# Pacing of the background GLA and SSD state-update work against the foreground matrix products, and the placement of the adaLN weight preloads in it

A Trainium2 kernel in Tile, reviewed for correctness before it was run.

## The reference

~~~python
import jax, jax.numpy as jnp
from jax import lax
import numpy as np
D_MODEL = 2048
BATCH = 1
SEQ = 256
DEPTH = 1
DEC_BATCH = 8
DEC_SEQ = 8
PAST_LEN = 2048
PAGE_SIZE = 128
GLA_HEADS = 4
GLA_DK = D_MODEL // 2 // GLA_HEADS
GLA_DV = D_MODEL // GLA_HEADS
GLA_GATE_RANK = 16
GLA_GATE_TAU = 16.0
GLA_CHUNK = 64
SSD_INNER = 2 * D_MODEL
SSD_HEAD_DIM = 64
SSD_HEADS = SSD_INNER // SSD_HEAD_DIM
SSD_GROUPS = 8
SSD_HPG = SSD_HEADS // SSD_GROUPS
SSD_STATE = 128
SSD_CONV = 4
SSD_CONV_DIM = SSD_INNER + 2 * SSD_GROUPS * SSD_STATE
SSD_CHUNK = 64
D_FF = ((8 * D_MODEL // 3 + 255) // 256) * 256
N_ADA = 6
EPS = 1e-6
SPLIT_SIZES = (GLA_HEADS * GLA_DK, GLA_HEADS * GLA_DK, GLA_HEADS * GLA_DV, GLA_HEADS * GLA_DV,
               GLA_GATE_RANK, SSD_INNER, SSD_CONV_DIM, SSD_HEADS, 2 * D_MODEL)
N_IN = sum(SPLIT_SIZES)
kernel_name = "hybrid_gla_ssd_adaln_decoder_step"
def rms_norm(x):
    xf = x.astype(jnp.float32)
    return (xf * lax.rsqrt(jnp.mean(xf * xf, axis=-1, keepdims=True) + EPS)).astype(x.dtype)
def _chunk(a, L, n):
    B, T = a.shape[:2]
    a = jnp.pad(a.astype(jnp.float32), [(0, 0), (0, n * L - T)] + [(0, 0)] * (a.ndim - 2))
    return jnp.moveaxis(a.reshape(B, n, L, *a.shape[2:]), 1, 0)
def gla_chunked(q, k, v, log_a, S0):
    B, T, H, _ = q.shape
    L = min(GLA_CHUNK, T)
    n = -(-T // L)
    qc, kc, vc, gc = [jnp.swapaxes(_chunk(a, L, n), 2, 3) for a in (q, k, v, log_a)]
    mask = jnp.tril(jnp.ones((L, L), dtype=bool))
    def step(S, inp):
        qi, ki, vi, gi = inp
        b = jnp.cumsum(gi, axis=2)
        q_ = qi * jnp.exp(b)
        k_ = ki * jnp.exp(-b)
        att = jnp.where(mask, jnp.einsum('bhtk,bhsk->bhts', q_, k_), 0.0)
        o = jnp.einsum('bhtk,bhkv->bhtv', q_, S) + jnp.einsum('bhts,bhsv->bhtv', att, vi)
        bL = b[:, :, -1:, :]
        S = jnp.exp(bL[:, :, 0, :])[..., None] * S + jnp.einsum('bhsk,bhsv->bhkv', ki * jnp.exp(bL - b), vi)
        return S, o
    S, o = lax.scan(step, S0.astype(jnp.float32), (qc, kc, vc, gc))
    o = jnp.moveaxis(jnp.swapaxes(o, 2, 3), 0, 1).reshape(B, n * L, H, GLA_DV)[:, :T]
    return o, S
def ssd_chunked(xh, dt, A, Bm, Cm, h0):
    Bsz, T = xh.shape[:2]
    L = min(SSD_CHUNK, T)
    n = -(-T // L)
    xc, dtc, Bc, Cc = [_chunk(a, L, n) for a in (xh, dt, Bm, Cm)]
    mask = jnp.tril(jnp.ones((L, L), dtype=bool))[None, :, :, None, None]
    def step(h, inp):
        xi, dti, Bi, Ci = inp
        cs = jnp.cumsum(dti * A, axis=1)
        seg = cs[:, :, None] - cs[:, None, :]
        decay = jnp.exp(jnp.where(mask, seg, -jnp.inf))
        cb = jnp.einsum('btgn,bsgn->btsg', Ci, Bi)
        w = cb[..., None] * decay * dti[:, None]
        y = jnp.einsum('btsgh,bsghp->btghp', w, xi)
        y = y + jnp.exp(cs)[..., None] * jnp.einsum('btgn,bghpn->btghp', Ci, h)
        dL = jnp.exp(cs[:, -1:] - cs) * dti
        h = jnp.exp(cs[:, -1])[..., None, None] * h + jnp.einsum('bsgh,bsghp,bsgn->bghpn', dL, xi, Bi)
        return h, y
    h, y = lax.scan(step, h0.astype(jnp.float32), (xc, dtc, Bc, Cc))
    y = jnp.moveaxis(y, 0, 1).reshape(Bsz, n * L, SSD_GROUPS, SSD_HPG, SSD_HEAD_DIM)[:, :T]
    return y, h
def causal_conv(u, buf, w, b):
    T = u.shape[1]
    full = jnp.concatenate([buf.astype(u.dtype), u], axis=1)
    out = b + sum(full[:, i:i + T] * w[i] for i in range(SSD_CONV))
    return out, full[:, -(SSD_CONV - 1):]
def mixer(h, S_gla, h_ssm, conv_buf, w_in, w_gla_gate, b_gla_gate, gla_norm, w_gla_proj,
          conv_w, conv_b, dt_bias, A_log, d_skip, ssd_norm, w_ssd_proj, w_mix_out):
    Bsz, T, _ = h.shape
    dtype = h.dtype
    proj = h @ w_in
    points, acc = [], 0
    for s in SPLIT_SIZES[:-1]:
        acc += s
        points.append(acc)
    q, k, v, r, glr, z, xbc, dt, gates = jnp.split(proj, points, axis=-1)
    q = q.reshape(Bsz, T, GLA_HEADS, GLA_DK) * (GLA_DK ** -0.5)
    k = k.reshape(Bsz, T, GLA_HEADS, GLA_DK)
    v = v.reshape(Bsz, T, GLA_HEADS, GLA_DV)
    log_a = jax.nn.log_sigmoid((glr @ w_gla_gate + b_gla_gate).astype(jnp.float32)) / GLA_GATE_TAU
    o, S_new = gla_chunked(q, k, v, log_a.reshape(Bsz, T, GLA_HEADS, GLA_DK), S_gla)
    o = (rms_norm(o) * gla_norm).reshape(Bsz, T, GLA_HEADS * GLA_DV).astype(dtype) * jax.nn.silu(r)
    y_a = o @ w_gla_proj
    xbc, conv_new = causal_conv(xbc, conv_buf, conv_w, conv_b)
    xbc = jax.nn.silu(xbc)
    xs, Bm, Cm = jnp.split(xbc, [SSD_INNER, SSD_INNER + SSD_GROUPS * SSD_STATE], axis=-1)
    xh = xs.reshape(Bsz, T, SSD_GROUPS, SSD_HPG, SSD_HEAD_DIM)
    Bm = Bm.reshape(Bsz, T, SSD_GROUPS, SSD_STATE)
    Cm = Cm.reshape(Bsz, T, SSD_GROUPS, SSD_STATE)
    dtp = jax.nn.softplus((dt + dt_bias).astype(jnp.float32)).reshape(Bsz, T, SSD_GROUPS, SSD_HPG)
    A = -jnp.exp(A_log.astype(jnp.float32)).reshape(SSD_GROUPS, SSD_HPG)
    y, h_new = ssd_chunked(xh, dtp, A, Bm, Cm,
                           h_ssm.reshape(Bsz, SSD_GROUPS, SSD_HPG, SSD_HEAD_DIM, SSD_STATE))
    y = y + d_skip.reshape(SSD_GROUPS, SSD_HPG)[..., None].astype(jnp.float32) * xh.astype(jnp.float32)
    y = y.reshape(Bsz, T, SSD_INNER) * jax.nn.silu(z.astype(jnp.float32))
    y = rms_norm(y.reshape(Bsz, T, SSD_GROUPS, SSD_INNER // SSD_GROUPS)).reshape(Bsz, T, SSD_INNER)
    y_b = (y * ssd_norm).astype(dtype) @ w_ssd_proj
    g_a, g_b = jnp.split(gates, 2, axis=-1)
    merged = jax.nn.sigmoid(g_a) * y_a + jax.nn.sigmoid(g_b) * y_b
    return (merged @ w_mix_out, S_new,
            h_new.reshape(Bsz, SSD_HEADS, SSD_HEAD_DIM, SSD_STATE), conv_new)
def trunk(x, c, S_gla, h_ssm, conv_buf, params):
    (w_ada, b_ada, w_in, w_gla_gate, b_gla_gate, gla_norm, w_gla_proj, conv_w, conv_b, dt_bias,
     A_log, d_skip, ssd_norm, w_ssd_proj, w_mix_out, w_ffn_in, w_ffn_out, final_norm) = params
    new_gla, new_ssm, new_conv = [], [], []
    for l in range(DEPTH):
        mod = (jax.nn.silu(c) @ w_ada[l] + b_ada[l])[:, None, :]
        sh1, sc1, g1, sh2, sc2, g2 = jnp.split(mod, N_ADA, axis=-1)
        h = rms_norm(x) * (1 + sc1) + sh1
        m, S, hs, cb = mixer(h, S_gla[l], h_ssm[l], conv_buf[l], w_in[l], w_gla_gate[l], b_gla_gate[l],
                             gla_norm[l], w_gla_proj[l], conv_w[l], conv_b[l], dt_bias[l], A_log[l],
                             d_skip[l], ssd_norm[l], w_ssd_proj[l], w_mix_out[l])
        x = x + g1 * m
        h = rms_norm(x) * (1 + sc2) + sh2
        gt, up = jnp.split(h @ w_ffn_in[l], 2, axis=-1)
        x = x + g2 * ((jax.nn.silu(gt) * up) @ w_ffn_out[l])
        new_gla.append(S)
        new_ssm.append(hs)
        new_conv.append(cb)
    y = rms_norm(x) * final_norm
    return y, jnp.stack(new_gla), jnp.stack(new_ssm), jnp.stack(new_conv)
def setup_inputs(seed: int = 0) -> dict:
    key = jax.random.key(seed)
    ks = jax.random.split(key, 32)
    f32 = jnp.float32
    nrm = lambda k, shape, s: jax.random.normal(k, shape, f32) * s
    u = jax.random.uniform(ks[20], (DEPTH, SSD_HEADS), f32)
    dt0 = jnp.exp(u * (jnp.log(0.1) - jnp.log(0.001)) + jnp.log(0.001))
    return {
        "x_prompt": nrm(ks[0], (BATCH, SEQ, D_MODEL), 1.0),
        "x_sample": nrm(ks[1], (DEC_BATCH, DEC_SEQ, D_MODEL), 1.0),
        "c_prompt": nrm(ks[2], (BATCH, D_MODEL), 1.0),
        "c_sample": nrm(ks[3], (DEC_BATCH, D_MODEL), 1.0),
        "state_gla": nrm(ks[4], (DEPTH, DEC_BATCH, GLA_HEADS, GLA_DK, GLA_DV), 0.5),
        "state_ssm": nrm(ks[5], (DEPTH, DEC_BATCH, SSD_HEADS, SSD_HEAD_DIM, SSD_STATE), 0.1),
        "state_conv": nrm(ks[6], (DEPTH, DEC_BATCH, SSD_CONV - 1, SSD_CONV_DIM), 1.0),
        "w_ada": nrm(ks[7], (DEPTH, D_MODEL, N_ADA * D_MODEL), D_MODEL ** -0.5),
        "b_ada": nrm(ks[8], (DEPTH, N_ADA * D_MODEL), 0.02),
        "w_in": nrm(ks[9], (DEPTH, D_MODEL, N_IN), D_MODEL ** -0.5),
        "w_gla_gate": nrm(ks[10], (DEPTH, GLA_GATE_RANK, GLA_HEADS * GLA_DK), GLA_GATE_RANK ** -0.5),
        "b_gla_gate": nrm(ks[11], (DEPTH, GLA_HEADS * GLA_DK), 0.1),
        "gla_norm": 1.0 + nrm(ks[12], (DEPTH, GLA_DV), 0.02),
        "w_gla_proj": nrm(ks[13], (DEPTH, GLA_HEADS * GLA_DV, D_MODEL), (GLA_HEADS * GLA_DV) ** -0.5),
        "conv_w": nrm(ks[14], (DEPTH, SSD_CONV, SSD_CONV_DIM), SSD_CONV ** -0.5),
        "conv_b": nrm(ks[15], (DEPTH, SSD_CONV_DIM), 0.02),
        "dt_bias": dt0 + jnp.log(-jnp.expm1(-dt0)),
        "A_log": jnp.log(jax.random.uniform(ks[16], (DEPTH, SSD_HEADS), f32, 1.0, 16.0)),
        "d_skip": 1.0 + nrm(ks[17], (DEPTH, SSD_HEADS), 0.02),
        "ssd_norm": 1.0 + nrm(ks[18], (DEPTH, SSD_INNER), 0.02),
        "w_ssd_proj": nrm(ks[19], (DEPTH, SSD_INNER, D_MODEL), SSD_INNER ** -0.5),
        "w_mix_out": nrm(ks[21], (DEPTH, D_MODEL, D_MODEL), D_MODEL ** -0.5),
        "w_ffn_in": nrm(ks[22], (DEPTH, D_MODEL, 2 * D_FF), D_MODEL ** -0.5),
        "w_ffn_out": nrm(ks[23], (DEPTH, D_FF, D_MODEL), D_FF ** -0.5),
        "final_norm": 1.0 + nrm(ks[24], (D_MODEL,), 0.02),
    }
def reference(x_prompt, x_sample, c_prompt, c_sample, state_gla, state_ssm, state_conv,
              w_ada, b_ada, w_in, w_gla_gate, b_gla_gate, gla_norm, w_gla_proj, conv_w, conv_b,
              dt_bias, A_log, d_skip, ssd_norm, w_ssd_proj, w_mix_out, w_ffn_in, w_ffn_out, final_norm):
    params = (w_ada, b_ada, w_in, w_gla_gate, b_gla_gate, gla_norm, w_gla_proj, conv_w, conv_b, dt_bias,
              A_log, d_skip, ssd_norm, w_ssd_proj, w_mix_out, w_ffn_in, w_ffn_out, final_norm)
    bp = x_prompt.shape[0]
    zero_gla = jnp.zeros((DEPTH, bp, GLA_HEADS, GLA_DK, GLA_DV), jnp.float32)
    zero_ssm = jnp.zeros((DEPTH, bp, SSD_HEADS, SSD_HEAD_DIM, SSD_STATE), jnp.float32)
    zero_conv = jnp.zeros((DEPTH, bp, SSD_CONV - 1, SSD_CONV_DIM), x_prompt.dtype)
    y_prompt, gla_p, ssm_p, conv_p = trunk(x_prompt, c_prompt, zero_gla, zero_ssm, zero_conv, params)
    y_sample, gla_s, ssm_s, conv_s = trunk(x_sample, c_sample, state_gla, state_ssm, state_conv, params)
    return (y_prompt, y_sample, gla_p, ssm_p, conv_p, gla_s, ssm_s, conv_s)
_first_inputs = setup_inputs
def setup_inputs(seed=0):
    import zlib
    import numpy as np
    out = dict(_first_inputs(seed))
    spreads = {}
    factors = {}
    for name, (base, spread) in spreads.items():
        noise = np.random.default_rng([zlib.crc32(name.encode()), seed]).standard_normal(out[name].shape)
        drawn = base * np.exp(spread * noise) if base else spread * noise
        out[name] = __import__('jax').numpy.asarray(drawn.astype(out[name].dtype))
    for name, factor in factors.items():
        out[name] = (out[name] * factor).astype(out[name].dtype)
    return out
_narrow_inputs = setup_inputs
def setup_inputs(seed=0):
    out = dict(_narrow_inputs(seed))
    wider = {'gla_norm': 11.2, 'd_skip': 12.0, 'ssd_norm': 9.54, 'final_norm': 3.16}
    for name, times in wider.items():
        mean = out[name].mean()
        out[name] = (mean + times * (out[name] - mean)).astype(out[name].dtype)
    return out
_drawn_inputs = setup_inputs
def setup_inputs(seed=0):
    import zlib
    import numpy as np
    out = dict(_drawn_inputs(seed))
    spreads = {}
    factors = {}
    for name, (base, spread) in spreads.items():
        noise = np.random.default_rng([zlib.crc32(name.encode()), seed]).standard_normal(out[name].shape)
        drawn = base * np.exp(spread * noise) if base else spread * noise
        out[name] = __import__('jax').numpy.asarray(drawn.astype(out[name].dtype))
    for name, factor in factors.items():
        out[name] = (out[name] * factor).astype(out[name].dtype)
    return out
~~~

## The kernel before

This version passed the check below.

Parts that the change does not touch are left out, as marked.

~~~python
from contextlib import ExitStack
import numpy as np
import concourse.bass as bass
import concourse.bacc as bacc
import concourse.tile as tile
from concourse import mybir
from concourse.bass_utils import run_bass_kernel_spmd
F32 = mybir.dt.float32
F32R = mybir.dt.float32r
I32 = mybir.dt.int32
AF = mybir.ActivationFunctionType
ALU = mybir.AluOpType
PSUM = bass.MemoryType.PSUM
DRAM = bass.MemoryType.DRAM
D = 2048
NT = 320
NP = 256
NS = 64
KT = 16
EPS = 1e-6
GH = 4
NG = 8
FFC = (8, 8, 6)
ADA_ORDER = [1, 5, 2, 6, 3, 7] + list(range(8, 24))
NQ = 21
N_S = 10
N_ST = 10
N_N = 5
GATE_Q = 1
FLUSH = 2
SPARE = (8, 16)
AHEAD0 = 4
AHEAD = 4
NORM_SLOTS = (2, 5)
S_AHEAD = 2
GLA_ORDER = ("i5", "i7", "p0", "i6", "i8", "p1", "i10", "i9", "p2", "i11")
C_MASK = 0
C_SEL = 448
C_ROW = 512
C_N = 516
E_ONES = 0
E_IDENT = 128
E_BA = 256
E_N = 352
V_GN = 0
V_SN = 4
V_FN = 36
V_DS = 52
V_CB = 84
V_CW = 132
V_N = 324
def hybrid_kernel(tc, ctx, a, o):
    nc = tc.nc
    V, S, G = nc.vector, nc.scalar, nc.gpsimd
    const = ctx.enter_context(tc.tile_pool(name="const", bufs=1))
    stage = ctx.enter_context(tc.tile_pool(name="stage", bufs=2))
    pool = ctx.enter_context(tc.tile_pool(name="pool", bufs=1))
    psum = ctx.enter_context(tc.tile_pool(name="psum", bufs=1, space=PSUM))
    dram = ctx.enter_context(tc.tile_pool(name="dram", bufs=1, space=DRAM))
    ctx.enter_context(tc.manual_schedule(engines={mybir.EngineType.PE}))
    def qtile(dt=F32, name="q"):
        t = pool.tile([128, 4, NT], dt, tag="q", bufs=NQ, name=name)
        return t
    def stile(shape, dt=F32, name="s"):
        t = pool.tile(shape, dt, tag="s", bufs=N_S, name=name)
        return t
    def ntile(shape, dt=F32, name="n"):
        t = pool.tile(shape, dt, tag="n", bufs=N_N, name=name)
        return t
    def mm_ps():
        t = psum.tile([128, 512], F32, tag="mm", bufs=4, name="mm")
        return t
    def ax_ps(name="ax"):
        t = psum.tile([128, 512], F32, tag="ax", bufs=3, name=name)
        return t
    erl = const.tile([128, E_N], F32)
    cst = const.tile([128, C_N], F32)
    vec = const.tile([128, V_N], F32)
# ... lines 79 to 82 left out
    eps_t = const.tile([128, 1], F32)
    one_t = const.tile([128, 1], F32)
    mod = const.tile([128, 96, 9], F32)
# ... lines 86 to 97 left out
    T = Tensor()
# ... lines 99 to 102 left out
    def after(x, y):
        tc.add_manual_dep(x.ins, y.ins.name, mybir.DependencyInfo(mybir.DependencyClass.NoSync, mybir.DependencyReason.DATA),
# ... lines 105 to 128 left out
    def load_raw(src, spare=False):
        if spare:
            raw = pool.tile([128, 1024], F32, tag="q", bufs=NQ, name="araw")
        else:
            raw = stage.tile([128, 1024], F32, tag="raw", bufs=4, name="raw")
# ... lines 134 to 137 left out
    def split_w(raw):
        whi = stage.tile([128, 1024], F32R, tag="whi", bufs=3, name="whi")
        wlo = stage.tile([128, 1024], F32R, tag="wlo", bufs=3, name="wlo")
        return (whi, wlo), split(whi, wlo, raw)
    class Stream:
# ... lines 143 to 152 left out
        def ahead(self, n):
            self.fetch(n)
            while len(self.parts) < min(self.used + n, len(self.plan)):
                i = len(self.parts)
                part, ops = split_w(self.raws[i])
                self.parts.append(part)
                hold = self.hold.pop(0) if self.hold else None
                for x, y in zip(ops, hold or ()):
                    after(x, y)
# ... lines 162 to 166 left out
    STAGES = ((0, (0,)), (0, (1,)), (1, (0, 1)), (2, (0, 1)), (3, (0, 1)))
    COLS = (1, 2, 4, 3, 0)
    def win(i):
        return [("w_in", i, q) for q in range(4)]
    def plan():
        p = []
        for w in GLA_ORDER:
            p += win(int(w[1:])) if w[0] == "i" else [("w_gp", int(w[1:]), n) for n in range(4)]
        for g in range(NG):
            base = 12 + 5 * (g // 2)
# ... lines 177 to 179 left out
            p += win(base + 2 + 2 * (g % 2))
            p += [("w_gp", 3, n) for n in range(4)] if g == 0 else [("w_sp", g - 1, n) for n in range(4)]
        for c in range(4):
            p += win(32 + c)
# ... lines 184 to 195 left out
    c_s = const.tile([128, KT, 32], F32)
# ... lines 197 to 200 left out
    class Ada:
# ... lines 202 to 212 left out
        def load(self, small=False, spare=False):
            if self.units:
                src, c, b0, nb, q = self.units.pop(0)
                if small:
                    raws = []
                    for h in range(4):
                        raw = stile([128, 512], name="araw")
                        now(nc.sync.dma_start(raw, src[:, h * 512:(h + 1) * 512]))
                        raws.append(raw)
                else:
                    raws = [load_raw(src[:, h * 1024:(h + 1) * 1024], spare or c < 8) for h in range(2)]
                self.loaded.append((c, b0, nb, q, raws))
        def preload(self):
            if len(self.units) > 4 and not self.loaded:
                self.load()
        def mm(self):
            self.flush()
            self.unit()
        def unit(self):
# ... lines 232 to 234 left out
            if q == 0:
                t = psum.tile([128, 512], F32, tag="ad", bufs=1, name="ad")
# ... lines 237 to 240 left out
            for j in range(m):
                T.matmul(self.ps[32 * (j % 4):32 * (j % 4) + 32, :w], c_s[:, m * q + j, :],
                         raws[j // n][:, (j % n) * w:(j % n) * w + w], start=q == 0 and j < 4,
                         stop=q == nb - 1 and j >= m - 4, tile_position=(0, 32 * (j % 4)))
            if q == nb - 1:
                part = stile([128, 512], name="adap")
                S.copy(part[:, :w], self.ps[:, :w])
                self.parts.append((c, b0, nb, part))
        def flush(self):
            while self.parts:
# ... lines 251 to 257 left out
                src = pool.tile([128, nb, 9], F32, tag="ada", bufs=1, name="strips")
                V.tensor_reduce(out=src, in_=p2[:, 0:128 * nb].rearrange("p (a j m) -> p a m j", j=4, m=32)[:, :, 0:9],
                                axis=mybir.AxisListType.X, op=ALU.add)
                if c // 4 in (1, 4):
                    x = V.scalar_tensor_tensor(out=dst, in0=src, scalar=1.0, in1=bias, op0=ALU.add, op1=ALU.add)
                else:
                    x = tt(V, dst, src, bias, ALU.add)
                if self.hold:
# ... lines 266 to 269 left out
        def busy(self):
            return bool(self.units or self.loaded)
    ada = Ada()
    def block(ps, wh, wl, xh, xl, start, stop):
        T.matmul(ps, wh, xh, start=start, stop=False)
        T.matmul(ps, wh, xl, start=False, stop=False)
        T.matmul(ps, wl, xh, start=False, stop=stop)
    def quad_mm(pss, name, xq, first, last, evac, n_ada, apart, later):
        xh, xl = xq
        if n_ada:
            ada.load()
        for h in range(2):
            wh, wl = stream.take(name + (h,))
            for mb in range(4):
                for k2 in range(2):
                    kk = 2 * h + k2
                    c = k2 * 512 + mb * 128
                    block(pss[mb][:, :NT], wh[:, c:c + 128], wl[:, c:c + 128],
                          xh[:, kk], xl[:, kk], first and kk == 0, last and kk == 3)
                if mb == 0:
                    stream.ahead(1 if apart and last and h == 1 else S_AHEAD)
                if h == 0 and mb == 1 and later is not None:
                    later()
                if last and h == 1 and evac is not None:
                    evac(mb, pss)
                bg.tick()
        if n_ada:
            ada.mm()
    quad_no = [0]
    ada_every = [0]
    def gemm(names, quads, evac, apart=False):
        pss = [mm_ps() for _ in range(4)]
        n = len(names)
        for q in range(n):
            quad_no[0] += 1
            xq = quads(q) if callable(quads) else quads[q]
            quad_mm(pss, names[q], xq, q == 0, q == n - 1, evac,
                    1 if ada_every[0] and len(ada.units) > 4 and quad_no[0] % ada_every[0] == 0 and not ada.loaded else 0, apart,
                    (lambda: quads(q + 1)) if callable(quads) and q + 1 < n else None)
    def rstd_from(accs, n):
        ps = ax_ps("sum")
# ... lines 311 to 316 left out
    TOK = ((0, 0), (128, 0), (192, 64))
# ... lines 318 to 321 left out
    def rstd_rows(ps, n):
        v = const.tile([128, 3], F32, name="v")
# ... lines 324 to 331 left out
    def sq_acc(acc, src, first, eng):
        if first:
            act(acc, src, AF.Square)
        else:
            s = ntile([128, NT], name="sq")
            act(s, src, AF.Square)
# ... lines 338 to 348 left out
    dt_tok = const.tile([128, 3, 64], F32)
    cs_tok = const.tile([128, 3, 64], F32)
    nd_tok = const.tile([128, 64], F32)
    dL_tok = const.tile([128, 2, 64], F32)
    dtL_tok = const.tile([64, 64], F32)
    xs_tok = const.tile([128, 512], F32)
    ws = const.tile([128, 8, 64], F32)
    w_pad = [xs_tok, ws]
    ecs_r = const.tile([128, 64], F32)
    cs_d = dram.tile([64, NT], F32)
    def ssd_prep(xd):
# ... lines 360 to 364 left out
        eA = const.tile([64, 1], F32)
# ... lines 366 to 398 left out
        for tb in range(3):
            w = 128 if tb < 2 else 64
            T.transpose(ps[:w, 64 * tb:64 * tb + 64], dt[:, 128 * tb:128 * tb + w], ident[:64, :64])
            T.transpose(ps[:w, 192 + 64 * tb:256 + 64 * tb], cs[:, 128 * tb:128 * tb + w], ident[:64, :64])
# ... lines 403 to 423 left out
    def quarter(i):
        return slice(32 * i, 32 * i + 32)
    def stack_v(x, hf):
        m = stile([96, 512], F32R, name="mv")
        src = x[quarter(hf)]
        S.copy(m[quarter(hf)], src)
        S.copy(m[quarter(2)], src)
        tt(V, m[quarter(1 - hf)], src, m[quarter(hf)].bitcast(F32), ALU.subtract)
        return m
    def stack_k(ps, hf, n):
        R = pool.tile([96, n, 128], F32R, tag="k", bufs=3, name="R")
        src = ps[quarter(hf), 0:128 * n].rearrange("p (a b) -> p a b", a=n)
        S.copy(R[quarter(0)], src)
        S.copy(R[quarter(1)], src)
        tt(V, R[quarter(2)], src, R[quarter(hf)].bitcast(F32), ALU.subtract)
        return [stack_stationary(R[:, i]) for i in range(n)]
    ya = [None] * 4
# ... lines 441 to 444 left out
    def gla_gate(H, hd):
        gw = pool.tile([128, 256], F32, tag="k", bufs=3, name="gw")
        nc.sync.dma_start(gw[64:81], a["wg"][hd])
        d64 = ntile([128, NT], name="d64")
        now(nc.sync.dma_start(d64, a["d64"]))
# ... lines 450 to 467 left out
            V.tensor_tensor_scan(out=b, data0=d64, data1=mn,
                                 initial=0.0, op0=ALU.mult, op1=ALU.add)
            act(eb[:, kb], b, AF.Exp, scale=1.0 / 16)
            act(enb[:, kb], b, AF.Exp, scale=-1.0 / 16)
            bp = b[:, :NP].rearrange("p (c t) -> p c t", t=64)
            tt(V, d[:, :NP].rearrange("p (c t) -> p c t", t=64),
               bp[:, :, 63:64].to_broadcast([128, 4, 64]), bp, ALU.subtract)
            tt(V, seqs(d), seqs(b)[:, :, 7:8].to_broadcast([128, 8, 8]), seqs(b), ALU.subtract)
            act(ed[:, kb], d, AF.Exp, scale=1.0 / 16)
            yield
    def gla_begin(hd, apart=False):
        H = heads[hd]
        H.hd = hd
        H.gate = gla_gate(H, hd)
        next(H.gate)
        if not apart:
            next(H.gate)
        H.KK = []
        for kb in range(2):
            kkt = pool.tile([128, 1280], F32, tag="q", bufs=NQ, name="KK")
            now(G.memset(kkt[:, 64:128], 0.0))
            now(G.memset(kkt[:, 704:768], 0.0))
            H.KK.append(kkt)
        H.qpad = stile([128, 2, 8, 32], name="qpad")
        now(G.memset(H.qpad, 0.0))
        H.kx = stile([128, 2, 128], name="kx")
        H.kes = H.kx[:, :, 64:128]
        return H
    def gla_qk(H, mb, pss):
        kb = mb % 2
        ps = pss[mb]
        if mb < 2:
            qe, qpad = H.qe, H.qpad
            V.scalar_tensor_tensor(out=qe[:, kb], in0=ps[:, :NT], scalar=1.0 / 16, in1=H.eb[:, kb],
                                   op0=ALU.mult, op1=ALU.mult)
            for hf in range(2):
                G.tensor_copy(qpad[:, kb, 4 * hf:4 * hf + 4, 8 * hf:8 * hf + 8],
                              qe[:, kb, NP + 32 * hf:NP + 32 * hf + 32].rearrange("p (b t) -> p b t", t=8))
            return
        kk, ed, enb = H.KK[kb], H.ed, H.enb
        p4 = ps[:, :NP].rearrange("p (c t) -> p c t", t=64)
        ke = bass.AP(tensor=kk.tensor, offset=kk.offset, ap=[list(kk.ap[0]), [320, 4], [1, 64]])
        kd = bass.AP(tensor=kk.tensor, offset=kk.offset + 256, ap=[list(kk.ap[0]), [320, 4], [1, 64]])
        tt(V, kd, p4, ed[:, kb, :NP].rearrange("p (c t) -> p c t", t=64), ALU.mult)
        tt(V, ke, p4, enb[:, kb, :NP].rearrange("p (c t) -> p c t", t=64), ALU.mult)
        tt(V, H.kes[:, kb], ps[:, NP:NT], enb[:, kb, NP:], ALU.mult)
        tt(V, H.kx[:, kb, 0:64], ps[:, NP:NT], ed[:, kb, NP:], ALU.mult)
        for i in (1, 2, 3):
            G.tensor_scalar(out=kk[:, 256 * (i + 1):256 * (i + 1) + 64 * i],
                            in0=kk[:, 256 * i:256 * i + 64 * i],
                            scalar1=H.eb[:, kb, 64 * i + 63:64 * i + 64], scalar2=None, op0=ALU.mult)
    class States:
        def __init__(self, srcs, dsts):
            self.srcs, self.dsts = srcs, dsts
            self.tiles = []
        def load(self, n):
            while len(self.tiles) < min(len(self.srcs), n):
                st = pool.tile([128, 512], F32, tag="st", bufs=N_ST, name="st")
                now(nc.sync.dma_start(st, self.srcs[len(self.tiles)]))
                self.tiles.append(st)
        def read(self, ps, stationary, n, start, stop):
            self.load(4 * n + 8)
            for j in range(4):
                T.matmul(ps[32 * j:32 * j + 32, :], stationary[j], self.tiles[4 * n + j],
                         start=start, stop=stop, tile_position=(0, 32 * j))
        def update(self, n, j, k, v, apply):
            i = 4 * n + j
            ps = ax_ps("upd")
            T.matmul(ps, k, v, start=True, stop=True)
            apply(self.tiles[i], ps)
            nc.sync.dma_start(self.dsts[i], self.tiles[i])
    def gla_work(H):
        hd, vT, KK, qe, kx = H.hd, H.vT, H.KK, H.qe, H.kx
        order = [(4 * hf + j, kb) for hf in range(2) for kb in range(2) for j in range(4)]
        states = States([a["S_gla"][hd, b, kb] for b, kb in order], [o["gla_s"][hd, b, kb] for b, kb in order])
        yield 6 if hd else 12
        states.load(4)
        yield 4
        psK = ax_ps("kT")
        for kb in range(2):
            T.transpose(psK[0:64, 128 * kb:128 * kb + 128], kx[:, kb, 0:64], ident)
        ps = ax_ps("vT")
        for mb in range(4):
            T.transpose(ps[0:64, 128 * mb:128 * mb + 128], vT[:, mb, NP:], ident)
        S.copy(xs_tok[0:64], ps[0:64])
        hst = [stack_k(psK, hf, 2) for hf in range(2)]
        ada.preload()
        yield 4
        psA = ax_ps("inter")
        for n in range(4):
            hf, kb = divmod(n, 2)
            if kb == 0:
                mv = stack_v(xs_tok, hf)
            states.read(psA, [H.qpad[:, kb, 4 * hf + j] for j in range(4)], n, n == 0, n == 3)
            ada.unit()
            yield 1
            for j in range(4):
                tok = NP + 8 * (4 * hf + j) + 7
                def decay(st, ps, kb=kb, tok=tok):
                    V.scalar_tensor_tensor(out=st, in0=st, scalar=H.eb[:, kb, tok:tok + 1], in1=ps,
                                           op0=ALU.mult, op1=ALU.add)
                states.update(n, j, hst[hf][kb][:, j], mv, decay)
                if j == 0:
                    ada.flush()
                if j == 1 and n < 3:
                    ada.preload()
                yield 1
        inter = stile([128, 512], name="inter")
        S.copy(inter, psA)
        vt = []
        for tb in range(2):
            ps = ax_ps("vT")
            for mb in range(4):
                T.transpose(ps[:, 128 * mb:128 * mb + 128], vT[:, mb, 128 * tb:128 * tb + 128], ident)
            v = stile([128, 512], name="vtok")
            S.copy(v, ps)
            vt.append(v)
            yield
        att = stile([128, 448], name="att")
        now(G.memset(att, 0.0))
        ps = ax_ps("att")
        for i in range(4):
            for kb in range(2):
                T.matmul(ps[:, 64 * i:64 * i + 64], KK[kb][:, 256 * i:256 * i + 128],
                         qe[:, kb, 64 * i:64 * i + 64], start=kb == 0, stop=kb == 1)
        yield
        for i in (2, 3):
            for kb in range(2):
                T.matmul(ps[:, 128 + 64 * i:192 + 64 * i], KK[kb][:, 256 * i + 128:256 * i + 256],
                         qe[:, kb, 64 * i:64 * i + 64], start=kb == 0, stop=kb == 1)
        for kb in range(2):
            T.matmul(ps[0:64, 384:448], H.kes[:, kb], qe[:, kb, NP:], start=kb == 0, stop=kb == 1)
        V.copy_predicated(att[:, 0:384], mask[:, 0:384].bitcast(I32), ps[:, 0:384])
        V.copy_predicated(att[0:64, 384:448], mask[0:64, 384:448].bitcast(I32), ps[0:64, 384:448])
        yield
        inter = stile([128, 512], name="inter")
        S.copy(inter, psA)
        k4 = stile([128, 2, 256], name="k4")
        for sb in range(2):
            ps = ax_ps("k4")
            for kb in range(2):
                T.transpose(ps[:, 128 * kb:128 * kb + 128], KK[kb][:, 1024 + 128 * sb:1152 + 128 * sb], ident)
            S.copy(k4[:, sb], ps[:, 0:256])
            yield
        oT = qtile(name="oT")
        ss = ntile([128, NT], name="ss")
        for mb in range(4):
            c = slice(128 * mb, 128 * mb + 128)
            ps = ax_ps("o")
            T.matmul(ps[:, 0:256], vt[0][:, c], att[:, 0:256], start=True, stop=False)
            T.matmul(ps[:, 128:256], vt[1][:, c], att[:, 256:384], start=False, stop=True)
            T.matmul(ps[:, 256:320], xs_tok[0:64, c], att[0:64, 384:448], start=True, stop=False)
            T.matmul(ps[:, 256:320], inter[:, c], sel, start=False, stop=True)
            S.copy(oT[:, mb], ps[:, :NT])
            sq_acc(ss, oT[:, mb], mb == 0, G)
            yield
        yield 4
        while H.r is None:
            yield
        rs = rstd_from([ss], 512)
        H.hi = qtile(F32R, name="ohi")
        H.lo = qtile(F32R, name="olo")
        for mb in range(4):
            V.scalar_tensor_tensor(out=oT[:, mb], in0=oT[:, mb], scalar=vec[:, V_GN + mb:V_GN + mb + 1],
                                   in1=rs, op0=ALU.mult, op1=ALU.mult)
            tt(G, oT[:, mb], oT[:, mb], H.r[:, mb], ALU.mult)
            split(H.hi[:, mb], H.lo[:, mb], oT[:, mb])
        for kb in range(2):
            ps = ax_ps("fin")
            for sb in range(2):
                T.matmul(ps, k4[:, sb, 128 * kb:128 * kb + 128], vt[sb], start=sb == 0, stop=sb == 1)
                yield
            fs = stile([128, 512], name="fs")
            S.copy(fs, ps)
            nc.sync.dma_start(o["gla_p"][hd, kb], fs)
    def accumulate(acc_q, mb, ps, first):
        dst = acc_q[:, mb]
        if first:
            S.copy(dst, ps[:, :NT])
        else:
            tt(V, dst, dst, ps[:, :NT], ALU.add)
    def project(w, g, hl, acc_q, first, name):
# ... lines 650 to 654 left out
    def gla_proj(H):
        project("w_gp", H.hd, (H.hi, H.lo), ya, H.hd == 0, "ya")
    nc.sync.dma_start(erl, a["erl"])
    xq = []
# ... lines 659 to 662 left out
    for _ in range(4):
        ada.load()
    acc = ntile([128, NT], name="ss")
    for k in range(KT):
        sq_acc(acc, xq[k // 4][:, k % 4], k == 0, V)
    r1 = rstd_from([acc], D)
    def normed(q, h):
        part = xq[q][:, 2 * h:2 * h + 2]
        return tt(V, part, part, r1.unsqueeze(1).to_broadcast([128, 2, NT]), ALU.mult)
    ada.hold = normed(0, 0)
    for _ in range(4):
        ada.mm()
    ada.flush()
    now(nc.sync.dma_start(cst, a["cst"]))
    now(nc.sync.dma_start(vec, a["vec"]))
    dtv = const.tile([64, 2], F32)
# ... lines 679 to 690 left out
    for _ in range(AHEAD0):
        ada.load()
    cols = {ci: qtile(name="col") for ci in COLS}
    for t in w_pad:
        G.memset(t, 0.0)
    glr = const.tile([128, NT], F32)
    V.memset(glr[64:96], 1.0)
    stream.hold = [None, next_h(0, (0, 1))]
    for si, (q, halves) in enumerate(STAGES):
        hi, lo = hq[q]
        n_units = 4 if si == 0 else 8 if si < 4 else 0
        slots = 4 * len(COLS) * len(halves)
        spare = SPARE[len(halves) - 1]
# ... lines 704 to 715 left out
        for ci in COLS:
            dst = cols[ci]
            stream.fetch(len(halves) + 4)
            if si == 4 and ci == 2:
                gla_begin(0)
            pss = [mm_ps() for _ in range(4)]
            for n, h in enumerate(halves):
                wh, wl = stream.take(("w_in", ci, q, h))
                for mb in range(4):
                    for k2 in range(2):
                        kk = 2 * h + k2
                        c = k2 * 512 + mb * 128
                        block(pss[mb][:, :NT], wh[:, c:c + 128], wl[:, c:c + 128], hi[:, kk], lo[:, kk],
                              n == 0 and k2 == 0, n == len(halves) - 1 and k2 == 1)
                    if n == len(halves) - 1:
                        if mb == 0:
                            stream.ahead(2)
                        accumulate(dst, mb, pss[mb], si == 0)
                    slot += 1
                    if si < 4 and slot in NORM_SLOTS[:len(nh)]:
                        now(normed(nq, nh[NORM_SLOTS.index(slot)]))
                    if len(ada.units) > 64 and len(ada.loaded) < AHEAD:
                        ada.load()
                    if done < n_units and (done + 1) * (slots - spare) <= slot * n_units:
                        ada.mm()
                        done += 1
                    elif si < 4 and slot == slots - spare + FLUSH:
                        ada.flush()
                        next_h(nq, [2 * h + k for h in nh for k in range(2)])
                        if si == 3:
# ... lines 746 to 752 left out
    H = heads[0]
# ... lines 754 to 756 left out
    H = gla_begin(1)
# ... lines 758 to 764 left out
    def gla_qk_gemm(hd):
        H = gla_begin(hd, True)
        def quads(q):
            if q == GATE_Q:
                next(H.gate, None)
            return hq[q]
        gemm(win(3 * hd), quads, lambda mb, pss: gla_qk(H, mb, pss))
    def gla_v_gemm(hd):
        H = heads[hd]
        H.vT = qtile(name="vT")
        gemm(win(3 * hd + 1), hq, lambda mb, pss: S.copy(H.vT[:, mb], pss[mb][:, :NT]))
    def gla_r_gemm(hd):
        H = heads[hd]
        r = qtile(name="r")
        def evac(mb, pss):
            act(r[:, mb], pss[mb][:, :NT], AF.Silu)
            if mb == 3:
                H.r = r
        gemm(win(3 * hd + 2), hq, evac)
    def gla_next(hd):
        bg.drain()
        bg.add(gla_work(heads[hd]))
        gla_proj(heads[hd - 1])
    gla_r_gemm(1)
    gla_v_gemm(2)
# ... lines 790 to 801 left out
        def f(mb, pss):
            ps = pss[mb]
            u = stile([128, 352], name="u")
            us = u[:, 259:347].rearrange("p (b t) -> p b t", t=11)
            first = S.copy(u[:, 3:259], ps[:, :NP])
            after(G.memset(u[:, 0:3], 0.0), first)
            after(G.tensor_copy(us[:, :, 0:3], cvs[:, mb].rearrange("p (b t) -> p b t", t=3)), first)
            S.copy(us[:, :, 3:11], seqs(ps))
            G.tensor_copy(cvo[:, mb, 0:3], u[:, 256:259])
            G.tensor_copy(cvo[:, mb, 3:27].rearrange("p (b t) -> p b t", t=3), us[:, :, 8:11])
            i = 4 * ck + mb
            cw = V_CW + 4 * i
            av = ntile([128, 352], name="cacc")
            V.tensor_scalar(out=av[:, 0:344], in0=u[:, 0:344], scalar1=vec[:, cw:cw + 1],
                            scalar2=vec[:, V_CB + i:V_CB + i + 1], op0=ALU.mult, op1=ALU.add)
            for k in (1, 2, 3):
                V.scalar_tensor_tensor(out=av[:, 0:344], in0=u[:, k:k + 344], scalar=vec[:, cw + k:cw + k + 1],
                                       in1=av[:, 0:344], op0=ALU.mult, op1=ALU.add)
            act(dst[:, mb, :NP], av[:, 0:256], AF.Silu)
            act(seqs(dst[:, mb]), av[:, 259:347].rearrange("p (b t) -> p b t", t=11)[:, :, 0:8], AF.Silu)
            if mb == 3:
                nc.sync.dma_start(o["conv_o"][ck], cvo)
        return f
    def conv_gemm(ck, wi, name):
        cvs = pool.tile([128, 4, 24], F32, tag="cvs", bufs=1, name="cvs")
        now(nc.sync.dma_start(cvs, a["conv_s"][ck]))
        cvo = pool.tile([128, 4, 27], F32, tag="cvo", bufs=1, name="cvo")
        dst = qtile(name=name)
        gemm(win(wi), hq, conv_evac(ck, dst, cvs, cvo))
        return dst
    def bc8(x):
        return x.unsqueeze(2).to_broadcast([x.shape[0], 8, 64])
    def v8(x):
        return x.rearrange("p (h d) -> p h d", d=64)
    class SsdGroup:
        pass
    def ssd_work(W):
        g, xs = W.g, W.xs
        Bc, Cc = W.bcm[:, 2 * (g % 2)], W.bcm[:, 2 * (g % 2) + 1]
        hsl = slice(8 * g, 8 * g + 8)
        states = States([a["S_ssm"][g, b] for b in range(8)], [o["ssm_s"][g, b] for b in range(8)])
        states.load(4)
        csb = []
        for i in range(2):
            t = qtile(name="csb")
            src = bass.AP(tensor=cs_d.tensor, offset=cs_d.offset + (8 * g + 4 * i) * NT,
                          ap=[[0, 128], [NT, 4], [1, NT]])
            now(nc.sync.dma_start(t, src))
            csb.append(t)
        cpad = pool.tile([128, 8, 32], F32, tag="k", bufs=3, name="cpad")
        now(G.memset(cpad, 0.0))
        for hf in range(2):
            G.tensor_copy(cpad[:, 4 * hf:4 * hf + 4, 8 * hf:8 * hf + 8],
                          Cc[:, NP + 32 * hf:NP + 32 * hf + 32].rearrange("p (b t) -> p b t", t=8))
        ecs = pool.tile([128, 8, 8], F32, tag="ecs", bufs=1, name="ecs")
        for i in range(2):
            act(ecs[:, 4 * i:4 * i + 4], csb[i][:, :, NP + 7::8], AF.Exp)
        yield 4
        ps = ax_ps("bT")
        T.transpose(ps[0:64, 0:128], Bc[:, NP:], ident)
        hst = [stack_k(ps, hf, 1)[0] for hf in range(2)]
        yield 4
        ps = ax_ps("xT")
        for mb in range(4):
            T.transpose(ps[0:64, 128 * mb:128 * mb + 128], xs[:, mb, NP:], ident)
        xl = stile([64, 512], name="xl")
        tt(V, v8(xl), v8(ps[0:64]), bc8(dtL_tok[:, hsl]), ALU.mult)
        tt(V, v8(xs_tok[0:64]), v8(ps[0:64]), bc8(dt_tok[0:64, 2, hsl]), ALU.mult)
        ada.preload()
        yield 4
        psA = ax_ps("inter")
        for hf in range(2):
            mv = stack_v(xl, hf)
            states.read(psA, [cpad[:, 4 * hf + j] for j in range(4)], hf, hf == 0, hf == 1)
            ada.unit()
            for j in range(4):
                st = states.tiles[4 * hf + j]
                tt(G, v8(st), v8(st), bc8(ecs[:, :, 4 * hf + j]), ALU.mult)
            yield 1
            for j in range(4):
                states.update(hf, j, hst[hf][:, j], mv, lambda st, ps: tt(V, st, st, ps, ALU.add))
                if j == 0:
                    ada.flush()
                if j == 1 and hf == 0:
                    ada.preload()
                yield 1
        inter = stile([128, 512], name="inter")
        tt(V, v8(inter), v8(psA), bc8(ecs_r[:, hsl]), ALU.mult)
        ps = ax_ps("cb")
        T.matmul(ps[:, 0:256], Bc[:, 0:128], Cc[:, 0:256], start=True, stop=True)
        T.matmul(ps[:, 256:384], Bc[:, 128:256], Cc[:, 128:256], start=True, stop=True)
        T.matmul(ps[0:64, 384:448], Bc[:, 256:320], Cc[:, 256:320], start=True, stop=True)
        cb = stile([128, 448], name="cb")
        tt(V, cb[:, 0:384], ps[:, 0:384], mask[:, 0:384], ALU.mult)
        tt(V, cb[0:64, 384:448], ps[0:64, 384:448], mask[0:64, 384:448], ALU.mult)
        wt = ws[0:64]
        for i in range(2):
            now(tt(V, wt[:, 4 * i:4 * i + 4], csb[i][0:64, :, NP:],
                   cs_tok[0:64, 2, 8 * g + 4 * i:8 * g + 4 * i + 4].unsqueeze(2).to_broadcast([64, 4, 64]),
                   ALU.subtract))
        V.tensor_scalar(out=wt, in0=wt, scalar1=0.0, scalar2=None, op0=ALU.min)
        act(wt, wt, AF.Exp)
        tt(V, wt, wt, cb[0:64, 384:448].unsqueeze(1).to_broadcast([64, 8, 64]), ALU.mult)
        yield
        xdt = []
        for tb in range(2):
            ps = ax_ps("xT")
            for mb in range(4):
                T.transpose(ps[:, 128 * mb:128 * mb + 128], xs[:, mb, 128 * tb:128 * tb + 128], ident)
            xt = stile([128, 512], name="xdt")
            tt(V, v8(xt), v8(ps), bc8(dt_tok[:, tb, hsl]), ALU.mult)
            xdt.append(xt)
            yield
        ps = ax_ps("bT")
        for tb in range(2):
            T.transpose(ps[:, 128 * tb:128 * tb + 128], Bc[:, 128 * tb:128 * tb + 128], ident)
        bt = stile([128, 2, 128], name="bt")
        S.copy(bt, ps[:, 0:256].rearrange("p (a b) -> p a b", a=2))
        xL = []
        for tb in range(2):
            xl = stile([128, 512], name="xL")
            tt(G, v8(xl), v8(xdt[tb]), bc8(dL_tok[:, tb, hsl]), ALU.mult)
            xL.append(xl)
        yield 3
        ps = ax_ps("fin")
        for tb in range(2):
            T.matmul(ps, bt[:, tb], xL[tb], start=tb == 0, stop=tb == 1)
            yield
        fs = stile([128, 512], name="fs")
        S.copy(fs, ps)
        nc.sync.dma_start(o["ssm_p"][g], fs)
        def weights(h):
            cbr = csb[h // 4][:, h % 4]
            hh = 8 * g + h
            w = pool.tile([128, 384], F32, tag="w", bufs=4, name="w")
            now(act(w[:, 0:128], cbr[:, 0:128], AF.Relu, scale=-1.0, bias=cs_tok[:, 0, hh:hh + 1]))
            now(act(w[:, 128:256], cbr[:, 128:256], AF.Relu, scale=-1.0, bias=nd_tok[:, hh:hh + 1]))
            now(act(w[:, 256:384], cbr[:, 128:256], AF.Relu, scale=-1.0, bias=cs_tok[:, 1, hh:hh + 1]))
            act(w, w, AF.Exp, scale=-1.0)
            tt(G, w, w, cb[:, 0:384], ALU.mult)
            return w
        ahead = [weights(0), weights(1)]
        yield 4
        for j in range(4):
            if j < 3:
                ahead += [weights(2 * j + 2), weights(2 * j + 3)]
            ps = ax_ps("y")
            w = [ahead.pop(0), ahead.pop(0)]
            for cols, lhs, rhs, first in (
                    (slice(0, 256), xdt[0], lambda e: w[e][:, 0:256], True),
                    (slice(128, 256), xdt[1], lambda e: w[e][:, 256:384], False),
                    (slice(256, 320), xs_tok, lambda e: ws[:, 2 * j + e], True),
                    (slice(256, 320), inter, lambda e: sel, False)):
                for e in range(2):
                    h = 2 * j + e
                    T.matmul(ps[64 * e:64 * e + 64, cols], lhs[:, 64 * h:64 * h + 64], rhs(e), start=first,
                             stop=not first, tile_position=(0, 64 * e))
            i = 4 * g + j
            V.scalar_tensor_tensor(out=xs[:, j], in0=xs[:, j], scalar=vec[:, V_DS + i:V_DS + i + 1],
                                   in1=ps[:, :NT], op0=ALU.mult, op1=ALU.add)
            yield 4
    def ssd_finish(W):
# ... lines 964 to 967 left out
        for j in range(4):
            tt(V if j == 3 else G, xs[:, j], xs[:, j], W.z[:, j], ALU.mult)
            sq_acc(ss, xs[:, j], j == 0, V)
        yield 8
# ... lines 972 to 982 left out
    ya_d = dram.tile([4, 128, 4, NT], F32)
    bcm = None
    wprev = None
    for g in range(NG):
# ... lines 987 to 989 left out
        W = SsdGroup()
# ... lines 991 to 1001 left out
        if g == 0:
            gla_proj(prev)
            for n in range(4):
                nc.sync.dma_start(ya_d[n], ya[n])
        else:
            ssd_proj(wprev)
        wprev = W
# ... lines 1009 to 1031 left out
    def residual(dst, ps, blk):
        V.scalar_tensor_tensor(out=dst[:, :NP], in0=ps[:, :NP], scalar=mod[:, blk, 0:1], in1=dst[:, :NP],
                               op0=ALU.mult, op1=ALU.add)
        t = pool.tile([128, 8, 8], F32, tag="rs", bufs=2, name="rt")
        tt(V, t, seqs(ps), bc_seq(blk), ALU.mult)
        return tt(V, seqs(dst), seqs(dst), t, ALU.add)
    def last_apart(accs, src, i):
        if i < KT - 1:
            sq_acc(accs[0], src, i == 0, G if i == 12 else V)
            return None
        sq = ntile([128, NT], name="sq")
# ... lines 1043 to 1050 left out
    for n in range(4):
# ... lines 1052 to 1066 left out
        if n == 3:
            ada_every[0] = 0
            for i in range(4):
                ada.load(i < 2, True)
        gemm([("w_mix", n, q) for q in range(4)], mq, evac_m, n == 3)
    for _ in range(2):
        ada.mm()
    ps2 = ax_ps("sum")
    rstd_sums(ps2, accs2)
    ada.mm()
    r2 = rstd_rows(ps2, D)
    ada.mm()
    def ada_end():
        yield 2
        ada.flush()
    bg.add(ada_end())
    h2 = []
    def next_h2(q):
        if q == len(h2):
# ... lines 1086 to 1088 left out
            for k in range(4):
# ... lines 1090 to 1099 left out
                tt(V, lo[:, k, NP:], f[:, k, NP:], hi[:, k, NP:].bitcast(F32), ALU.subtract)
                if q == 0 and k == 1:
                    stream.hold = [(x, y)]
            h2.append((hi, lo))
# ... lines 1104 to 1107 left out
    for pi, nch in enumerate(FFC):
# ... lines 1109 to 1124 left out
        for n in range(4):
            def evac_o(mb, pss, n=n, pi=pi):
                x = x1[n][:, mb]
                done = residual(x, pss[mb], 80 + 4 * n + mb)
                if pi == len(FFC) - 1 and n == 3 and mb == 0:
                    sqrt_table(done)
                if pi == len(FFC) - 1:
# ... lines 1132 to 1180 left out
def kernel(**inputs):
# ... lines 1182 to 1235 left out
    a = {k: nc.dram_tensor(k, v.shape, mybir.dt.from_np(v.dtype), kind="ExternalInput").ap()
         for k, v in arr.items()}
    o = {k: nc.dram_tensor(k, s, F32, kind="ExternalOutput").ap() for k, s in outs.items()}
# ... lines 1239 to 1259 left out
~~~

## The change

The decode-state updates run as generators whose pieces are slotted between blocks of the foreground matrix products. The change spreads these pieces out: heads after the first start their state work earlier, and there is more foreground work between successive state updates. The next adaLN weight unit is requested as soon as the current one has been issued, so its DMA has more time to land before TensorE needs it. The arithmetic and the number of adaLN units are meant to stay the same.

~~~diff
--- before.py
+++ after.py
@@ -539,9 +539,9 @@
     def gla_work(H):
         hd, vT, KK, qe, kx = H.hd, H.vT, H.KK, H.qe, H.kx
         order = [(4 * hf + j, kb) for hf in range(2) for kb in range(2) for j in range(4)]
         states = States([a["S_gla"][hd, b, kb] for b, kb in order], [o["gla_s"][hd, b, kb] for b, kb in order])
-        yield 6 if hd else 12
+        yield 2 if hd else 12
         states.load(4)
         yield 4
         psK = ax_ps("kT")
         for kb in range(2):
@@ -559,8 +559,10 @@
             if kb == 0:
                 mv = stack_v(xs_tok, hf)
             states.read(psA, [H.qpad[:, kb, 4 * hf + j] for j in range(4)], n, n == 0, n == 3)
             ada.unit()
+            if n < 3:
+                ada.preload()
             yield 1
             for j in range(4):
                 tok = NP + 8 * (4 * hf + j) + 7
                 def decay(st, ps, kb=kb, tok=tok):
@@ -568,11 +570,9 @@
                                            op0=ALU.mult, op1=ALU.add)
                 states.update(n, j, hst[hf][kb][:, j], mv, decay)
                 if j == 0:
                     ada.flush()
-                if j == 1 and n < 3:
-                    ada.preload()
-                yield 1
+                yield 2 if j == 0 else 1
         inter = stile([128, 512], name="inter")
         S.copy(inter, psA)
         vt = []
         for tb in range(2):
@@ -873,19 +873,19 @@
         for hf in range(2):
             mv = stack_v(xl, hf)
             states.read(psA, [cpad[:, 4 * hf + j] for j in range(4)], hf, hf == 0, hf == 1)
             ada.unit()
+            if hf == 0:
+                ada.preload()
             for j in range(4):
                 st = states.tiles[4 * hf + j]
                 tt(G, v8(st), v8(st), bc8(ecs[:, :, 4 * hf + j]), ALU.mult)
             yield 1
             for j in range(4):
                 states.update(hf, j, hst[hf][:, j], mv, lambda st, ps: tt(V, st, st, ps, ALU.add))
                 if j == 0:
                     ada.flush()
-                if j == 1 and hf == 0:
-                    ada.preload()
-                yield 1
+                yield 2
         inter = stile([128, 512], name="inter")
         tt(V, v8(inter), v8(psA), bc8(ecs_r[:, hsl]), ALU.mult)
         ps = ax_ps("cb")
         T.matmul(ps[:, 0:256], Bc[:, 0:128], Cc[:, 0:256], start=True, stop=True)
~~~

## The check

The check is the build for the chip, then a run in the instruction-level simulator with its race detector on. The run must end, and the outputs must be finite and agree with the reference within bounds. The ways it can end:

A. it passes
B. a data race: two accesses to the same memory (SBUF, PSUM or DRAM) that nothing orders, a PSUM bank conflict among them
C. a semaphore race: a wait that different increments can meet, or an increment or clear that is not ordered with a wait and can change what the wait sees
D. deadlock or hang: instructions wait on each other for ever, whether the build finds the cycle, the simulator stops, or the run times out
E. NaN or inf turns up in an output or on the way
F. wrong values: finite, but they differ from the reference by more than the check allows
G. a read of memory that was never written or still holds another tile's data, or an access out of bounds
H. the build refuses the kernel: no space, an operand or instruction that the hardware rules do not allow, or a check of the builder such as low-precision accumulation
I. the chip stops the program with an error

## The review, before the run

The edit moves `yield` counts and two `ada.preload()` calls. No operand, shape, dtype, access pattern or start/stop flag changes. Tile still derives the semaphores. PE order is fixed by code order, so the main risk is a slot cycle: a tile waiting for a slot that only a later PE instruction frees.

**Tick counts.** A four-quad gemm gives 32 ticks.
- Heads 1 to 3: the opening wait loses 4 and the four trips gain 1 each. The update loop still ends at tick 34. Reads move from 14, 19, 24, 29 to 10, 16, 22, 28.
- `gla_begin(2)`, at tick 32 of head 1's work, meets the same order of `s` and `k` tiles as before.
- Head 0 grows from about 58 to 62 ticks, inside the 64 of `gla_r_gemm(1)` and `gla_v_gemm(2)`.
- `ssd_work` grows from 50 to 58, inside the 64 of the z gemm and the projection.
- `bg.drain()` in `gla_next` covers any GLA overrun of heads 0 to 2.

**`raw`, 4 slots.** This deserves the least trust. An adaLN unit outside the spare path takes two slots until `ada.unit()` reads them on PE.
- The pair is now held for nearly the whole GLA loop, leaving two slots for the weight stream.
- Stream raws are freed by their split. The split needs a `whi`/`wlo` slot, freed by PE work on an earlier part.
- Every stream part that PE needs before a unit had its raw first written before the next pair in code order, so the next pair cannot block it.
- The dangerous case is a unit placed too soon after its load. That distance grows from 3 ticks to 6 in GLA, and from 3 to 9 in SSD. The first preload before each loop keeps its 4 ticks.

**adaLN count.** Preloads per GLA head stay 1 + 3 against four units; SSD stays 1 + 1 against two. `preload` runs after `unit` has popped `loaded`, so its `not self.loaded` test holds. One doubt is `not ada.loaded` in `gemm`: a longer loaded span could suppress quad units if `ada_every` is nonzero here. The 32 units taken by the GLA and SSD work leave 32 for the gemms and the final four. The line that makes `ada_every` nonzero is not shown.

**`ad` bank.** One slot, same unit order. `part` is still flushed at `j == 0`, after the unit that completed it.

**`ax`, 3 banks.** `psA` is held through the loop and the update tiles use the other two. V drains each update without needing later PE work. Apart from the adaLN flush that `ada.mm` can run in `quad_mm`, the z gemm and the projection show no foreground use of `ax`.

**`st`, 10 slots.** `load(4 * n + 8)` asks for 8, 12, then 16 tiles. At n=2 it needs tiles 0 to 5 released, and all of those were updated and stored in earlier trips. The earlier `load(4)` follows a drain.

**`q`, 21 slots.** `csb` lives 8 ticks longer. While it is live the count is about 8 `hq` + 4 `yb` + `bcm` + `xs` + `z` + 2 `csb` + 2 previous hi/lo = 19. `ssd_finish` writes its hi/lo 8 ticks later than before. The next conv evacuation comes near tick 92.

**`s`, 10 slots.** The SSD peak is about 7 long-lived tiles (`inter`, `cb`, two `xdt`, `bt`, two `xL`). None meets the conv `u` tiles, which free without later PE work.

**`k`, 3 slots.** `cpad` with two `R`, or two `R` with `gw`: three at most, as before.

**Earlier reads.** `kx` is transposed at tick 6 instead of 10. Its V writes depend only on finished gemm blocks and the gate tiles `enb` and `ed`, so PE may stall but cannot cycle. `H.r` for head 3 is still awaited in the generator.

**Races and numerics.** `xs_tok`, `ws` and `ecs` keep their order of use. Accumulation groups and the order of sums are identical.

Chances: A 0.90, B 0.01, C 0.005, D 0.05, E 0.005, F 0.01, G 0.01, H 0.01, I 0.

Forecast: A.

## The result

The version passed the check. It also gave the right result on a Trainium2 chip.

## An earlier try

An earlier version of this change deadlocked:

~~~text
DeadlockException: Deadlock detected!
Tile KK_3460 (needed by I-3461, InstMemset from kernel.py::488) is waiting for a slot of tag 'q' of pool 'pool' (bufs=21); all of that tag's slots are held by KK_2229, KK_2232, col_251, gd_2197, gd_3443, ge_2196, ge_3442, hh_1157, hh_1591, hh_258, hh_771, hl_1158, hl_1592, hl_259, hl_772, r_2262, vT_2582, ya_3063, ya_3140, ya_3238, ya_3341.
Tile whi_3878 (needed by I-3880, InstTensorCopy from kernel.py::107) is waiting for a slot of tag 'whi' (without tag= or offset=, a tile's tag is its name) of pool 'stage' (bufs=3); all of that tag's slots are held by whi_3728, whi_3772, whi_3840.
Tile mm_3830 (needed by I-3854, InstMatmult from kernel.py::95) is waiting for a slot of tag 'mm' (without tag= or offset=, a tile's tag is its name) of pool 'psum' (bufs=4); all of that tag's slots are held by mm_3471, mm_3472, mm_3828, mm_3829.
Tile raw_4082 (needed by I-4083, InstDMACopy from kernel.py::134) is waiting for a slot of tag 'raw' (without tag= or offset=, a tile's tag is its name) of pool 'stage' (bufs=4); all of that tag's slots are held by raw_3876, raw_3910, raw_3967, raw_4025.
[cut]
~~~

From that version to this one:

~~~diff
--- before.py
+++ after.py
@@ -534,19 +534,19 @@
             i = 4 * n + j
             ps = ax_ps("upd")
             T.matmul(ps, k, v, start=True, stop=True)
             apply(self.tiles[i], ps)
             nc.sync.dma_start(self.dsts[i], self.tiles[i])
     def gla_work(H):
         hd, vT, KK, qe, kx = H.hd, H.vT, H.KK, H.qe, H.kx
         order = [(4 * hf + j, kb) for hf in range(2) for kb in range(2) for j in range(4)]
         states = States([a["S_gla"][hd, b, kb] for b, kb in order], [o["gla_s"][hd, b, kb] for b, kb in order])
-        yield 6 if hd else 12
+        yield 2 if hd else 12
         states.load(4)
         yield 4
         psK = ax_ps("kT")
         for kb in range(2):
             T.transpose(psK[0:64, 128 * kb:128 * kb + 128], kx[:, kb, 0:64], ident)
         ps = ax_ps("vT")
         for mb in range(4):
             T.transpose(ps[0:64, 128 * mb:128 * mb + 128], vT[:, mb, NP:], ident)
         S.copy(xs_tok[0:64], ps[0:64])
@@ -565,19 +565,19 @@
             yield 1
             for j in range(4):
                 tok = NP + 8 * (4 * hf + j) + 7
                 def decay(st, ps, kb=kb, tok=tok):
                     V.scalar_tensor_tensor(out=st, in0=st, scalar=H.eb[:, kb, tok:tok + 1], in1=ps,
                                            op0=ALU.mult, op1=ALU.add)
                 states.update(n, j, hst[hf][kb][:, j], mv, decay)
                 if j == 0:
                     ada.flush()
-                yield 2
+                yield 2 if j == 0 else 1
         inter = stile([128, 512], name="inter")
         S.copy(inter, psA)
         vt = []
         for tb in range(2):
             ps = ax_ps("vT")
             for mb in range(4):
                 T.transpose(ps[:, 128 * mb:128 * mb + 128], vT[:, mb, 128 * tb:128 * tb + 128], ident)
             v = stile([128, 512], name="vtok")
             S.copy(v, ps)
~~~

## Which parts matter

Each of these was run through the same check:

- the change without its part at lines 543 to 543 (from `yield 6 if hd else 12`) of the kernel before: passed the check
- the change without its part at lines 563 to 563 (from `yield 1`) of the kernel before: read memory that it had not written, or went out of bounds ("RuntimeError: Attempt to read data for sbuf tensor mod_76 (id: 11) accessed memory that's uninitialized")
- the change without its part at lines 572 to 574 (from `if j == 1 and n < 3:`) of the kernel before: passed the check

## Why

The arithmetic is untouched, so the first places to look are slot order and the count of adaLN units. The runs decide one place for each.

**The `q` slots at `gla_begin(2)`.** PE order is code order. `GLA_ORDER` runs `p0`, `i6`, `i8`, and head 1's `gla_work` starts just before `p0`. `gla_begin(2)` opens `i6` and needs two `q` slots for head 2's `KK` tiles. Head 1's `KK`, its `gd` gate tile, v and r hold theirs until the `vT` transposes, attention, `k4` and output pieces after its update loop.

The earlier try shows what happens when those pieces slip too late.
- The waiter is `KK_3460`, first written by the memset `I-3461`. Its holders include `KK_2229` and `KK_2232`. They were made 33 and 30 ids before `r_2262`, the tile of `gla_r_gemm(1)`, too few for the column products that follow `gla_begin(0)`, so they belong to head 1.
- Ids count one per tile or instruction. After 3460 come two memsets, the second `KK` with two memsets, `qpad` with one, and `kx` (3468). The four `mm` tiles of `i6` are then 3469 to 3472.
- So `mm_3471` and `mm_3472` are `pss[2]` and `pss[3]`. Their evacuation in `gla_qk` writes the `KK` tiles that have no slot.
- The next gemm, `gla_r_gemm(2)`, has `mm_3828` to `mm_3831`. PE stops at `I-3854`, which needs `mm_3830`. Head 1's last reads of its `KK` must lie behind that instruction, since the tiles are still held.

In code order: `KK_3460` first, then `I-3854`, then head 1's releasing reads. `KK_3460` waits for the reads, the reads sit behind `I-3854` on PE, and `I-3854` waits for evacuations that need `KK_3460`. The waits on `whi` and `raw` fit as consequences of the stopped PE.

**How late is too late.** The yields up to the end of the update loop, for heads 1 to 3:
- Before: 6 + 4 + 4 + 4 × 5 = 34.
- This version: 2 + 4 + 4 + 4 × 6 = 34, the same position.
- Without the `yield 6 if hd` part: 38, passed.
- Without the part at 572 to 574: 30, passed.
- Earlier try: 6 + 4 + 4 + 4 × 9 = 50, deadlock.

All five have the same number of yields, so a fixed extra cost per yield would cancel in the comparison. The limit lies between 4 and 16 units beyond the old position. The shorter opening wait is therefore not needed to pass; it restores the old position exactly.

**The adaLN count.** Each GLA head needs one preload before the loop and three in it, for four `ada.unit()` calls. Without the new `if n < 3:` call, and with the old `j == 1` call gone, trips 1 to 3 have nothing loaded. That run read uninitialised bytes of `mod_76`. When both calls were present the check passed: `not self.loaded` makes a second call do nothing until a unit has taken the first load.

**What is not settled.** `bg.tick` and the body of `project` are left out, so neither the ticks per yield nor the ticks that `p0` gives are known. At one tick per unit, and 32 ticks for each of `p0` and `i6`, the earlier try would read head 1's `KK` for the last time near tick 55. `I-3854` would come near tick 66, after it, and the deadlock contradicts that. The tool message is also cut. The SSD part was never left out on its own (not run). Its `yield 2` was already in the earlier try, which stopped in the GLA phase and says nothing about it.

## On a chip

This version gave the right result on a Trainium2 chip, and a deadlock over slots is found at the build, so that risk does not carry over to the chip. Whether the earlier preloads and wider spacing save any time is shown by nothing here. The PSUM skill page says overlapping accesses by two engines to one bank and quadrant raise an error without arbitration; one clean run fits the ordering being right but does not prove it for every timing.

## The review in hindsight

The forecast was right. The deciding step was "The update loop still ends at tick 34". That equality is what the earlier try lacked.

Two real flaws remain. The review put its least trust in `raw`, and its `q` paragraph counts only the SSD phase. The tight place was `q` at `gla_begin(2)`: head 2's `KK` pair against head 1's `KK`, gate, v and r tiles, with the `mm` evacuations of `gla_qk` closing the loop through PE. The review listed only `s` and `k` there. `KK` carries `tag="q"` in the printed code, so that tag could have been named there; the lines that make the gate and `ya` tiles are left out, so a full count could not be made from the print.

The review also used absolute ticks, such as "inside the 64 of `gla_r_gemm(1)` and `gla_v_gemm(2)`", which take one tick per unit of yield. `bg.tick` is left out, and the earlier deadlock does not fit that scale. Of its tick figures, the before-and-after differences over an unchanged number of yields are the well-founded ones.

Its count of 1 + 3 preloads against four units was right, and the run without the new preload confirms that it mattered.

## What to carry to other kernels

When a change only moves background work along an in-order engine, compare the position of each releasing read before and after, and look for a foreground instruction between the waiter and that read which itself waits on the waiter. Here keeping the position or moving it 4 units later passed, and 16 units later deadlocked. When a paired load-and-use call is moved, count loads against uses over every trip: removing one call and failing to add the other left `mod` partly unwritten.
